# A change to a kernel

A Trainium2 kernel in Tile. Each change is traced through the code before it is run; then its result is given, and at the end why.

## The inputs

From the reference program:

~~~python
D_MODEL = 1024
BATCH = 1
SEQ = 256
DEPTH = 2
N_MIXERS = 2
HEAD_DIM = 64
N_HEADS = D_MODEL // HEAD_DIM
MIX_WIDTH = N_HEADS * HEAD_DIM
N_KV_A = max(1, N_HEADS // 8)
N_KV_B = max(1, N_HEADS // 4)
WINDOW = 128
MOBA_BLOCK = 256
MOBA_TOPK = 3
MOBA_Q_CHUNK = 16
ROPE_THETA = 10000.0
NORM_EPS = 1e-5
NEG = -1e30
N_LAYERS_A = (DEPTH + 1) // 2
N_LAYERS_B = DEPTH // 2
IN_A = 2 * MIX_WIDTH + 2 * N_KV_A * HEAD_DIM
IN_B = 2 * MIX_WIDTH + 2 * N_KV_B * HEAD_DIM
kernel_name = "hybrid_swa_sink_moba_gated"
_drawn_inputs = setup_inputs
def setup_inputs(seed: int = 0) -> dict:
    key = jax.random.key(seed)
    ks = jax.random.split(key, 7)
    x = jax.random.normal(ks[0], (BATCH, SEQ, D_MODEL), jnp.float32)
    norm_g = 1.0 + 0.02 * jax.random.normal(ks[1], (DEPTH, D_MODEL), jnp.float32)
    w_in_a = jax.random.normal(ks[2], (N_LAYERS_A, D_MODEL, IN_A), jnp.float32) * D_MODEL ** -0.5
    sinks_a = jax.random.normal(ks[3], (N_LAYERS_A, N_HEADS), jnp.float32)
    w_in_b = jax.random.normal(ks[4], (N_LAYERS_B, D_MODEL, IN_B), jnp.float32) * D_MODEL ** -0.5
    w_out = jax.random.normal(ks[5], (DEPTH, MIX_WIDTH, D_MODEL), jnp.float32) * MIX_WIDTH ** -0.5
    final_g = 1.0 + 0.02 * jax.random.normal(ks[6], (D_MODEL,), jnp.float32)
    return {"x": x, "norm_g": norm_g, "w_in_a": w_in_a, "sinks_a": sinks_a,
            "w_in_b": w_in_b, "w_out": w_out, "final_g": final_g}
def setup_inputs(seed=0):
    import zlib
    import numpy as np
    out = dict(_drawn_inputs(seed))
    spreads = {}
    factors = {'norm_g': 8.0, 'sinks_a': 3.151, 'final_g': 2.729}
    for name, (base, spread) in spreads.items():
        noise = np.random.default_rng([zlib.crc32(name.encode()), seed]).standard_normal(out[name].shape)
        drawn = base * np.exp(spread * noise) if base else spread * noise
        out[name] = __import__('jax').numpy.asarray(drawn.astype(out[name].dtype))
    for name, factor in factors.items():
        out[name] = (out[name] * factor).astype(out[name].dtype)
    return out
~~~

## The kernel

This version passes the check below.

~~~python
from contextlib import ExitStack
import numpy as np
import concourse.bass as bass
import concourse.tile as tile
from concourse import mybir
from concourse._compat import with_exitstack
F32 = mybir.dt.float32
F32R = mybir.dt.float32r
AF = mybir.ActivationFunctionType
OP = mybir.AluOpType
S, D, H, HD, P = 256, 1024, 16, 64, 128
KT = D // P
T = S // P
KS = 2
EPS = 1e-5
NEG = -1e30
@with_exitstack
def trunk(ctx: ExitStack, tc: tile.TileContext, xT, gv, sinks, consts, wkva, w, outT):
    nc = tc.nc
    const = ctx.enter_context(tc.tile_pool(name="const", bufs=1))
    wp = ctx.enter_context(tc.tile_pool(name="wp", bufs=4))
    act = ctx.enter_context(tc.tile_pool(name="act", bufs=1))
    work = ctx.enter_context(tc.tile_pool(name="work", bufs=2))
    psum = ctx.enter_context(tc.tile_pool(name="psum", bufs=2, space=bass.MemoryType.PSUM))
    h = const.tile([P, KT, S], F32)
    for i in range(2):
        nc.scalar.dma_start(h[:, 4 * i:4 * i + 4], xT[:, 4 * i:4 * i + 4])
    g = const.tile([P, 3, KT], F32)
    nc.scalar.dma_start(g, gv)
    cst = const.tile([P, 896], F32)
    nsink = const.tile([P, H], F32)
    ident = cst[:, 0:128]
    cs = cst[:, 128:384].rearrange("p (c t d) -> p c t d", c=2, t=T)
    mask = {0: cst[:, 640:896], 1: cst[:, 384:640]}
    m0 = cst[:, 768:896]
    chunks = []
    def load(src):
        n = src.shape[-1]
        t = []
        for i in range(KT // KS):
            r = wp.tile([P, KS, n], F32, name="wraw", bufs=4)
            nc.sync.dma_start(r, src[:, KS * i:KS * i + KS])
            t.append(r)
        chunks.append(t)
    def split(j):
        hi, lo = [], []
        for r in chunks[j]:
            n = r.shape[-1]
            a = wp.tile([P, KS, n], F32R, name="whi", bufs=6)
            b = wp.tile([P, KS, n], F32R, name="wlo", bufs=6)
            nc.scalar.activation(a, r, AF.Copy)
            nc.vector.tensor_sub(b, r, a.bitcast(F32))
            for k in range(KS):
                hi.append(a[:, k])
                lo.append(b[:, k])
        return hi, lo
    load(wkva)
    nc.scalar.dma_start(cst, consts)
    nc.scalar.dma_start(nsink, sinks)
    for j in range(w.shape[0]):
        load(w[j])
    ones = const.tile([P, 2], F32)
    nc.vector.memset(ones, 1.0)
    mhalf = const.tile([P, T], F32)
    nc.vector.memset(mhalf, -0.5)
    sink = const.tile([P, H], F32)
    nc.vector.tensor_copy(sink, nsink)
    nc.vector.tensor_scalar(nsink, sink, -1.0, None, op0=OP.mult)
    acc = {}
    def split_h(layer, k):
        hi = act.tile([P, S], F32R, name=f"hh{k}")
        lo = act.tile([P, S], F32R, name=f"hl{k}")
        gc = g[:, layer, k:k + 1]
        nc.scalar.activation(hi, h[:, k], AF.Copy, scale=gc)
        nc.vector.scalar_tensor_tensor(lo, h[:, k], gc, hi.bitcast(F32), op0=OP.mult, op1=OP.subtract)
        return hi, lo
    def square(layer, k):
        if k == 0:
            a = work.tile([P, S], F32, name="acc")
            nc.scalar.activation(a, h[:, k], AF.Square)
            acc[layer] = a
        else:
            q = work.tile([P, S], F32, name="sq")
            nc.scalar.activation(q, h[:, k], AF.Square)
            nc.gpsimd.tensor_add(acc[layer], acc[layer], q)
    def stats(layer):
        a = acc[layer]
        ps = psum.tile([P, T, 2], F32, name="mm", bufs=3)
        for t in range(T):
            nc.tensor.matmul(ps[:, t], a[:, t * P:(t + 1) * P], ones, start=True, stop=True)
        ms = work.tile([P, T], F32, name="ms")
        nc.vector.tensor_scalar(ms, ps[:, :, 0], 1.0 / D, EPS, op0=OP.mult, op1=OP.add)
        r = work.tile([P, T], F32, name="rstd")
        nc.gpsimd.tensor_tensor(r, ms, mhalf, op=OP.pow)
        pr = psum.tile([P, S], F32, name="mm", bufs=3)
        for t in range(T):
            nc.tensor.matmul(pr[:, t * P:(t + 1) * P], r[:, t:t + 1].to_broadcast([P, P]), ident,
                             start=True, stop=True)
        return r, pr
    hs = [(split_h(0, k), square(0, k))[0] for k in range(KT)]
    for layer in range(2):
        nkv = 2 if layer == 0 else 4
        per = H // nkv
        if layer == 0:
            jq, jz, jo = [1, 2], [3, 4], [5, 6]
            jkv = 0
        else:
            jkv, jq, jz, jo = 7, [8, 9], [10, 11], [12, 13]
        def proj(hw, t, n):
            hi, lo = hw
            ps = psum.tile([P, n], F32, name="mm", bufs=3)
            for k in range(KT):
                xh = hs[k][0][:, t * P:(t + 1) * P]
                xl = hs[k][1][:, t * P:(t + 1) * P]
                nc.tensor.matmul(ps, xh, hi[k], start=k == 0, stop=False)
                nc.tensor.matmul(ps, xh, lo[k], start=False, stop=False)
                nc.tensor.matmul(ps, xl, hi[k], start=False, stop=k == KT - 1)
            return ps
        hw = split(jkv)
        pkv = [proj(hw, t, 2 * nkv * HD) for t in range(T)]
        rstd, pr = stats(layer)
        rh = work.tile([P, S], F32, name="rh")
        nc.vector.tensor_scalar(rh, pr, 0.5, None, op0=OP.mult)
        csr = work.tile([P, 2, T, HD], F32, name="csr")
        for t in range(T):
            nc.vector.tensor_scalar(csr[:, :, t], cs[:, :, t], rstd[:, t:t + 1], None, op0=OP.mult)
        def rope(ps, t, n):
            pv = ps.rearrange("p (n d) -> p n d", d=HD)
            t1 = work.tile([P, n, HD], F32, name="t1")
            t2 = work.tile([P, n, HD], F32, name="t2")
            nc.vector.tensor_mul(t1, pv, csr[:, 0, t, None, :].to_broadcast([P, n, HD]))
            nc.vector.tensor_mul(t2, pv, csr[:, 1, t, None, :].to_broadcast([P, n, HD]))
            nc.vector.tensor_sub(t1[:, :, :32], t1[:, :, :32], t2[:, :, 32:])
            nc.vector.tensor_add(t1[:, :, 32:], t1[:, :, 32:], t2[:, :, :32])
            return t1
        vs = act.tile([P, T, nkv, HD], F32, name="vs")
        ks = act.tile([P, nkv, 2, S], F32R, name="ks")
        for t in range(T):
            ps = pkv[t]
            nc.scalar.activation(vs[:, t], ps[:, nkv * HD:].rearrange("p (n d) -> p n d", d=HD), AF.Copy,
                                 scale=rstd[:, t:t + 1])
            kr = rope(ps[:, :nkv * HD], t, nkv)
            kst = work.tile([P, nkv, 3, HD], F32R, name="kst")
            nc.scalar.activation(kst[:, :, 0], kr, AF.Copy)
            nc.vector.tensor_sub(kst[:, :, 1], kr, kst[:, :, 0].bitcast(F32))
            nc.gpsimd.tensor_copy(kst[:, :, 2], kst[:, :, 0].bitcast(F32))
            for n0 in range(0, nkv, 2):
                pt = psum.tile([P, 4, P], F32, name="tr")
                for n in range(2):
                    for f in range(2):
                        nc.tensor.transpose(pt[:, 2 * n + f],
                                            kst[:, n0 + n, f:f + 2].rearrange("p a d -> p (a d)").bitcast(F32), ident)
                nc.scalar.activation(ks[:, n0:n0 + 2, :, t * P:(t + 1) * P],
                                     pt.rearrange("p (n f) s -> p n f s", n=2), AF.Copy)
        gt = [(act.tile([P, S], F32R, name=f"gh{k}"), act.tile([P, S], F32R, name=f"gl{k}")) for k in range(KT)]
        sz = act.tile([P, KT, S], F32, name="sz")
        def q_part(c):
            hw = split(jq[c])
            qs = act.tile([P, 8, S], F32R, name="qs", bufs=2)
            for t in range(T):
                ps = proj(hw, t, 512)
                q = rope(ps, t, 8)
                qst = work.tile([P, 8, 2, HD], F32R, name="qst")
                nc.scalar.activation(qst[:, :, 0], q, AF.Copy)
                nc.gpsimd.tensor_sub(qst[:, :, 1], q, qst[:, :, 0].bitcast(F32))
                for n0 in range(0, 8, 4):
                    pt = psum.tile([P, 4, P], F32, name="tr")
                    for n in range(4):
                        nc.tensor.transpose(pt[:, n],
                                            qst[:, n0 + n].rearrange("p a d -> p (a d)").bitcast(F32), ident)
                    nc.scalar.activation(qs[:, n0:n0 + 4, t * P:(t + 1) * P], pt, AF.Copy)
            return qs
        def attn(c, b, qs):
            nk = (b + 1) * P
            mx = work.tile([P, 8], F32, name="mx")
            nm = work.tile([P, 8], F32, name="nm")
            rs = work.tile([P, 8], F32, name="rs")
            pT = [work.tile([P, 8, P], F32, name=f"pT{kt}") for kt in range(b + 1)]
            es = work.tile([P, 8], F32, name="es")
            for q4 in range(2):
                sm = work.tile([P, 4, nk], F32, name="sm")
                hsl = slice(4 * q4, 4 * q4 + 4)
                for n0 in range(0, 4, 2):
                    sc = psum.tile([P, 2, S], F32, name="sc")
                    for n in range(2):
                        hd = 4 * q4 + n0 + n
                        kv = (8 * c + hd) // per
                        for f in range(2):
                            nc.tensor.matmul(sc[:, n], qs[:, hd, b * P:(b + 1) * P], ks[:, kv, f],
                                             start=f == 0, stop=f == 1)
                    for n in range(2):
                        hd = 4 * q4 + n0 + n
                        nc.vector.tensor_tensor_reduce(
                            out=sm[:, n0 + n], in0=sc[:, n, :nk], in1=m0 if b == 0 else mask[layer], scale=1.0,
                            scalar=-3e38, op0=OP.add, op1=OP.max, accum_out=mx[:, hd:hd + 1])
                if layer == 0:
                    ns = nsink[:, 8 * c + 4 * q4:8 * c + 4 * q4 + 4]
                    nc.vector.scalar_tensor_tensor(nm[:, hsl], mx[:, hsl], -0.125, ns, op0=OP.mult, op1=OP.min)
                    nc.vector.tensor_add(es[:, hsl], nm[:, hsl], sink[:, 8 * c + 4 * q4:8 * c + 4 * q4 + 4])
                    nc.scalar.activation(es[:, hsl], es[:, hsl], AF.Exp)
                else:
                    nc.vector.tensor_scalar(nm[:, hsl], mx[:, hsl], -0.125, None, op0=OP.mult)
                for n in range(4):
                    hd = 4 * q4 + n
                    nc.scalar.activation(sm[:, n], sm[:, n], AF.Exp, bias=nm[:, hd:hd + 1], scale=0.125,
                                         accum_out=rs[:, hd:hd + 1])
                if layer == 0:
                    nc.vector.tensor_add(rs[:, hsl], rs[:, hsl], es[:, hsl])
                ri = work.tile([P, 4], F32, name="ri")
                nc.vector.reciprocal(ri, rs[:, hsl])
                nc.gpsimd.tensor_mul(sm, sm, ri[:, :, None].to_broadcast([P, 4, nk]))
                for kt in range(b + 1):
                    pt = psum.tile([P, 4, P], F32, name="tr")
                    for n in range(4):
                        nc.tensor.transpose(pt[:, n], sm[:, n, kt * P:(kt + 1) * P], ident)
                    if kt == 0:
                        nc.scalar.activation(pT[kt][:, hsl], pt, AF.Copy)
                    else:
                        nc.vector.tensor_copy(pT[kt][:, hsl], pt)
            po = psum.tile([P, 4, P], F32, name="o", bufs=1)
            nv = 8 // per if per < 8 else 1
            for v in range(nv):
                kv = (8 * c) // per + v
                np_ = 4 // nv
                for par in range(2):
                    for kt in range(b + 1):
                        nc.tensor.matmul(po[64 * par:64 * par + 64, v * np_:(v + 1) * np_], vs[:, kt, kv],
                                         pT[kt][:, v * per + par:(v + 1) * per:2], start=kt == 0, stop=kt == b)
            return po
        def zproj(c):
            hi, lo = split(jz[c])
            for f in range(4):
                ps = psum.tile([P, S], F32, name="mm", bufs=3)
                for k in range(KT):
                    wh = hi[k][:, f * P:(f + 1) * P]
                    wl = lo[k][:, f * P:(f + 1) * P]
                    nc.tensor.matmul(ps, wh, hs[k][0], start=k == 0, stop=False)
                    nc.tensor.matmul(ps, wh, hs[k][1], start=False, stop=False)
                    nc.tensor.matmul(ps, wl, hs[k][0], start=False, stop=k == KT - 1)
                z = work.tile([P, S], F32, name="z")
                th = work.tile([P, S], F32, name="th")
                nc.vector.tensor_mul(z, ps, rh)
                nc.scalar.activation(th, z, AF.Tanh)
                nc.vector.scalar_tensor_tensor(sz[:, 4 * c + f], th, 1.0, z, op0=OP.add, op1=OP.mult)
        def gate(c, b, po):
            gf = work.tile([P, 4, P], F32, name="gf")
            sl = slice(b * P, (b + 1) * P)
            nc.vector.tensor_mul(gf, po, sz[:, 4 * c:4 * c + 4, sl])
            for f in range(4):
                gh, gl = gt[4 * c + f]
                nc.scalar.activation(gh[:, sl], gf[:, f], AF.Copy)
                nc.vector.tensor_sub(gl[:, sl], gf[:, f], gh[:, sl].bitcast(F32))
        qs0 = q_part(0)
        qs1 = q_part(1)
        po = attn(0, 0, qs0)
        zproj(0)
        gate(0, 0, po)
        po = attn(0, 1, qs0)
        gate(0, 1, po)
        zproj(1)
        for b in range(T):
            po = attn(1, b, qs1)
            gate(1, b, po)
        nhs = []
        for c in range(2):
            hi, lo = split(jo[c])
            for f in range(4):
                dt = 4 * c + f
                ps = psum.tile([P, S], F32, name="mm", bufs=3)
                for k in range(KT):
                    wh = hi[k][:, f * P:(f + 1) * P]
                    wl = lo[k][:, f * P:(f + 1) * P]
                    nc.tensor.matmul(ps, wh, gt[k][0], start=k == 0, stop=False)
                    nc.tensor.matmul(ps, wh, gt[k][1], start=False, stop=False)
                    nc.tensor.matmul(ps, wl, gt[k][0], start=False, stop=k == KT - 1)
                nc.vector.tensor_add(h[:, dt], h[:, dt], ps)
                if layer == 0:
                    nhs.append(split_h(1, dt))
                square(layer + 1, dt)
        hs = nhs
    rstd, pr = stats(2)
    rb = work.tile([P, S], F32, name="rh")
    nc.vector.tensor_copy(rb, pr)
    for k in range(KT):
        o = act.tile([P, S], F32, name="of", tag=f"hh{k}")
        nc.vector.scalar_tensor_tensor(o, h[:, k], g[:, 2, k:k + 1], rb, op0=OP.mult, op1=OP.mult)
        nc.sync.dma_start(outT[:, k], o)
def _constants():
    pos = np.arange(S, dtype=np.float32)
    inv = (10000.0 ** (-np.arange(0, HD, 2) / HD)).astype(np.float32)
    ang = pos[:, None] * inv[None, :]
    c, s = np.cos(ang), np.sin(ang)
    tab = np.stack([np.concatenate([c, c], 1), np.concatenate([s, s], 1)])
    tab = tab.reshape(2, T, P, HD).transpose(2, 0, 1, 3).reshape(P, 2 * T * HD)
    i = np.arange(P)[:, None]
    j = np.arange(P)[None, :]
    low = np.where(j <= i, 0.0, NEG)
    upp = np.where(j > i, 0.0, NEG)
    return np.concatenate([np.eye(P), tab, np.zeros((P, P)), low, upp, low], 1).astype(np.float32)
def kernel(x, norm_g, w_in_a, sinks_a, w_in_b, w_out, final_g):
    import concourse.bacc as bacc
    from concourse.bass_utils import run_bass_kernel_spmd
    def pack(a):
        return a.reshape(KT, P, -1, 512).transpose(2, 1, 0, 3)
    def feat(a):
        return a.reshape(-1, KT, P).transpose(2, 0, 1)
    x, norm_g, w_in_a, sinks_a, w_in_b, w_out, final_g = map(
        np.asarray, (x, norm_g, w_in_a, sinks_a, w_in_b, w_out, final_g))
    wa, wb = w_in_a[0], w_in_b[0]
    arrays = {
        "xT": x[0].T.reshape(KT, P, S).transpose(1, 0, 2),
        "gv": np.concatenate([feat(norm_g), feat(final_g)], 1),
        "sinks": np.broadcast_to(sinks_a, (P, H)),
        "consts": _constants(),
        "wkva": wa[:, 1024:1280].reshape(KT, P, 256).transpose(1, 0, 2),
        "w": np.concatenate([pack(wa[:, :1024]), pack(wa[:, 1280:]), pack(w_out[0]), pack(wb[:, 1024:1536]),
                             pack(wb[:, :1024]), pack(wb[:, 1536:]), pack(w_out[1])]),
    }
    arrays = {k: np.ascontiguousarray(v) for k, v in arrays.items()}
    nc = bacc.Bacc("TRN2", target_bir_lowering=False, num_devices=1)
    args = [nc.dram_tensor(k, v.shape, mybir.dt.from_np(v.dtype), kind="ExternalInput").ap()
            for k, v in arrays.items()]
    args.append(nc.dram_tensor("outT", (P, KT, S), F32, kind="ExternalOutput").ap())
    with tile.TileContext(nc) as tc:
        trunk(tc, *args)
    r = run_bass_kernel_spmd(nc, [arrays], core_ids=[0])
    o = r.results[0]["outT"]
    return np.ascontiguousarray(o.transpose(1, 0, 2).reshape(D, S).T)[None]
~~~

## The check

Each version is built for the chip and then run in the instruction-level simulator with its race detector on. The run must end, and the outputs must be finite and agree with the reference within bounds. A version can fail by a data race, a semaphore race, a deadlock, NaN or inf, wrong values, a read of memory that it has not written, or a refusal by the build. The simulator fills memory that was never written with NaN and refuses most reads of bytes that still belong to an earlier tile. Tile gives a tile its slot at its first write; tiles of one tag take their slots in the order in which the code first writes them, while other ready work may be reordered; a deadlock over slots is found when the kernel is built.

## Change 1, to the kernel above

~~~diff
--- before.py
+++ after.py
@@ -1,4 +1,4 @@
-from contextlib import ExitStack
+from contextlib import ExitStack, contextmanager
 import numpy as np
 import concourse.bass as bass
 import concourse.tile as tile
@@ -12,6 +12,8 @@
 KT = D // P
 T = S // P
 KS = 2
+PRI = dict(skv=-8, kv=1, sq0=2, q0=5, sz0=8, z0=30, a00=20, a01=22, sq1=10, q1=40, a10=42, a11=44, sz1=41, z1=50,
+           so0=48, o0=60, so1=61, o1=70)
 EPS = 1e-5
 NEG = -1e30
 @with_exitstack
@@ -22,11 +24,17 @@
     act = ctx.enter_context(tc.tile_pool(name="act", bufs=1))
     work = ctx.enter_context(tc.tile_pool(name="work", bufs=2))
     psum = ctx.enter_context(tc.tile_pool(name="psum", bufs=2, space=bass.MemoryType.PSUM))
+    @contextmanager
+    def at(p):
+        old = tc.cur_priority
+        tc.cur_priority = int(p * 1000)
+        yield
+        tc.cur_priority = old
     h = const.tile([P, KT, S], F32)
-    for i in range(2):
-        nc.scalar.dma_start(h[:, 4 * i:4 * i + 4], xT[:, 4 * i:4 * i + 4])
     g = const.tile([P, 3, KT], F32)
     nc.scalar.dma_start(g, gv)
+    for i in range(4):
+        nc.scalar.dma_start(h[:, 2 * i:2 * i + 2], xT[:, 2 * i:2 * i + 2])
     cst = const.tile([P, 896], F32)
     nsink = const.tile([P, H], F32)
     ident = cst[:, 0:128]
@@ -75,19 +83,18 @@
         nc.vector.scalar_tensor_tensor(lo, h[:, k], gc, hi.bitcast(F32), op0=OP.mult, op1=OP.subtract)
         return hi, lo
     def square(layer, k):
-        if k == 0:
-            a = work.tile([P, S], F32, name="acc")
-            nc.scalar.activation(a, h[:, k], AF.Square)
-            acc[layer] = a
+        q = work.tile([P, S], F32, name="sq", bufs=4)
+        nc.scalar.activation(q, h[:, k], AF.Square)
+        if k < 6 and k % 3:
+            nc.gpsimd.tensor_add(acc[layer][-1], acc[layer][-1], q)
         else:
-            q = work.tile([P, S], F32, name="sq")
-            nc.scalar.activation(q, h[:, k], AF.Square)
-            nc.gpsimd.tensor_add(acc[layer], acc[layer], q)
+            acc.setdefault(layer, []).append(q)
     def stats(layer):
         a = acc[layer]
         ps = psum.tile([P, T, 2], F32, name="mm", bufs=3)
         for t in range(T):
-            nc.tensor.matmul(ps[:, t], a[:, t * P:(t + 1) * P], ones, start=True, stop=True)
+            for i in range(len(a)):
+                nc.tensor.matmul(ps[:, t], a[i][:, t * P:(t + 1) * P], ones, start=i == 0, stop=i == len(a) - 1)
         ms = work.tile([P, T], F32, name="ms")
         nc.vector.tensor_scalar(ms, ps[:, :, 0], 1.0 / D, EPS, op0=OP.mult, op1=OP.add)
         r = work.tile([P, T], F32, name="rstd")
@@ -97,7 +104,9 @@
             nc.tensor.matmul(pr[:, t * P:(t + 1) * P], r[:, t:t + 1].to_broadcast([P, P]), ident,
                              start=True, stop=True)
         return r, pr
-    hs = [(split_h(0, k), square(0, k))[0] for k in range(KT)]
+    hs = [split_h(0, k) for k in range(KT)]
+    for k in range(KT):
+        square(0, k)
     for layer in range(2):
         nkv = 2 if layer == 0 else 4
         per = H // nkv
@@ -116,7 +125,9 @@
                 nc.tensor.matmul(ps, xh, lo[k], start=False, stop=False)
                 nc.tensor.matmul(ps, xl, hi[k], start=False, stop=k == KT - 1)
             return ps
-        hw = split(jkv)
+        with at(100 * layer + PRI["skv"]):
+            hw = split(jkv)
+        tc.cur_priority = int(1000 * (100 * layer + PRI["kv"]))
         pkv = [proj(hw, t, 2 * nkv * HD) for t in range(T)]
         rstd, pr = stats(layer)
         rh = work.tile([P, S], F32, name="rh")
@@ -155,7 +166,8 @@
         gt = [(act.tile([P, S], F32R, name=f"gh{k}"), act.tile([P, S], F32R, name=f"gl{k}")) for k in range(KT)]
         sz = act.tile([P, KT, S], F32, name="sz")
         def q_part(c):
-            hw = split(jq[c])
+            with at(B + PRI["sq%d" % c]):
+                hw = split(jq[c])
             qs = act.tile([P, 8, S], F32R, name="qs", bufs=2)
             for t in range(T):
                 ps = proj(hw, t, 512)
@@ -228,20 +240,22 @@
                                          pT[kt][:, v * per + par:(v + 1) * per:2], start=kt == 0, stop=kt == b)
             return po
         def zproj(c):
-            hi, lo = split(jz[c])
-            for f in range(4):
-                ps = psum.tile([P, S], F32, name="mm", bufs=3)
-                for k in range(KT):
-                    wh = hi[k][:, f * P:(f + 1) * P]
-                    wl = lo[k][:, f * P:(f + 1) * P]
-                    nc.tensor.matmul(ps, wh, hs[k][0], start=k == 0, stop=False)
-                    nc.tensor.matmul(ps, wh, hs[k][1], start=False, stop=False)
-                    nc.tensor.matmul(ps, wl, hs[k][0], start=False, stop=k == KT - 1)
-                z = work.tile([P, S], F32, name="z")
-                th = work.tile([P, S], F32, name="th")
-                nc.vector.tensor_mul(z, ps, rh)
-                nc.scalar.activation(th, z, AF.Tanh)
-                nc.vector.scalar_tensor_tensor(sz[:, 4 * c + f], th, 1.0, z, op0=OP.add, op1=OP.mult)
+            with at(B + PRI["sz%d" % c]):
+                hi, lo = split(jz[c])
+            with at(B + PRI["z%d" % c]):
+                for f in range(4):
+                    ps = psum.tile([P, S], F32, name="mm", bufs=3)
+                    for k in range(KT):
+                        wh = hi[k][:, f * P:(f + 1) * P]
+                        wl = lo[k][:, f * P:(f + 1) * P]
+                        nc.tensor.matmul(ps, wh, hs[k][0], start=k == 0, stop=False)
+                        nc.tensor.matmul(ps, wh, hs[k][1], start=False, stop=False)
+                        nc.tensor.matmul(ps, wl, hs[k][0], start=False, stop=k == KT - 1)
+                    z = work.tile([P, S], F32, name="z")
+                    th = work.tile([P, S], F32, name="th")
+                    nc.vector.tensor_mul(z, ps, rh)
+                    nc.scalar.activation(th, z, AF.Tanh)
+                    nc.vector.scalar_tensor_tensor(sz[:, 4 * c + f], th, 1.0, z, op0=OP.add, op1=OP.mult)
         def gate(c, b, po):
             gf = work.tile([P, 4, P], F32, name="gf")
             sl = slice(b * P, (b + 1) * P)
@@ -250,34 +264,43 @@
                 gh, gl = gt[4 * c + f]
                 nc.scalar.activation(gh[:, sl], gf[:, f], AF.Copy)
                 nc.vector.tensor_sub(gl[:, sl], gf[:, f], gh[:, sl].bitcast(F32))
-        qs0 = q_part(0)
-        qs1 = q_part(1)
-        po = attn(0, 0, qs0)
+        B = 100 * layer
+        def outp(c, last):
+            with at(B + PRI["so%d" % c]):
+                hi, lo = split(jo[c])
+            with at(B + PRI["o%d" % c]):
+                for dt in range(KT):
+                    ps = psum.tile([P, S], F32, name="mm", bufs=3)
+                    c0 = (dt % 4) * P
+                    for k in range(4):
+                        wh = hi[2 * k + dt // 4][:, c0:c0 + P]
+                        wl = lo[2 * k + dt // 4][:, c0:c0 + P]
+                        gh, gl = gt[4 * c + k]
+                        nc.tensor.matmul(ps, wh, gh, start=k == 0, stop=False)
+                        nc.tensor.matmul(ps, wh, gl, start=False, stop=False)
+                        nc.tensor.matmul(ps, wl, gh, start=False, stop=k == 3)
+                    nc.vector.tensor_add(h[:, dt], h[:, dt], ps)
+                    if last:
+                        if layer == 0:
+                            nhs.append(split_h(1, dt))
+                        square(layer + 1, dt)
+        def attn_c(c, qs):
+            for b in range(T):
+                with at(B + PRI["a%d%d" % (c, b)]):
+                    gate(c, b, attn(c, b, qs))
+        nhs = []
+        with at(B + PRI["q0"]):
+            qs0 = q_part(0)
         zproj(0)
-        gate(0, 0, po)
-        po = attn(0, 1, qs0)
-        gate(0, 1, po)
+        attn_c(0, qs0)
+        with at(B + PRI["q1"]):
+            qs1 = q_part(1)
         zproj(1)
-        for b in range(T):
-            po = attn(1, b, qs1)
-            gate(1, b, po)
-        nhs = []
-        for c in range(2):
-            hi, lo = split(jo[c])
-            for f in range(4):
-                dt = 4 * c + f
-                ps = psum.tile([P, S], F32, name="mm", bufs=3)
-                for k in range(KT):
-                    wh = hi[k][:, f * P:(f + 1) * P]
-                    wl = lo[k][:, f * P:(f + 1) * P]
-                    nc.tensor.matmul(ps, wh, gt[k][0], start=k == 0, stop=False)
-                    nc.tensor.matmul(ps, wh, gt[k][1], start=False, stop=False)
-                    nc.tensor.matmul(ps, wl, gt[k][0], start=False, stop=k == KT - 1)
-                nc.vector.tensor_add(h[:, dt], h[:, dt], ps)
-                if layer == 0:
-                    nhs.append(split_h(1, dt))
-                square(layer + 1, dt)
+        attn_c(1, qs1)
+        outp(0, False)
+        outp(1, True)
         hs = nhs
+    tc.cur_priority = 300000
     rstd, pr = stats(2)
     rb = work.tile([P, S], F32, name="rh")
     nc.vector.tensor_copy(rb, pr)
@@ -302,6 +325,8 @@
     from concourse.bass_utils import run_bass_kernel_spmd
     def pack(a):
         return a.reshape(KT, P, -1, 512).transpose(2, 1, 0, 3)
+    def pack_out(a):
+        return a.reshape(2, 4, P, 1024).transpose(0, 2, 1, 3).reshape(2, P, KT, 512)
     def feat(a):
         return a.reshape(-1, KT, P).transpose(2, 0, 1)
     x, norm_g, w_in_a, sinks_a, w_in_b, w_out, final_g = map(
@@ -313,8 +338,8 @@
         "sinks": np.broadcast_to(sinks_a, (P, H)),
         "consts": _constants(),
         "wkva": wa[:, 1024:1280].reshape(KT, P, 256).transpose(1, 0, 2),
-        "w": np.concatenate([pack(wa[:, :1024]), pack(wa[:, 1280:]), pack(w_out[0]), pack(wb[:, 1024:1536]),
-                             pack(wb[:, :1024]), pack(wb[:, 1536:]), pack(w_out[1])]),
+        "w": np.concatenate([pack(wa[:, :1024]), pack(wa[:, 1280:]), pack_out(w_out[0]), pack(wb[:, 1024:1536]),
+                             pack(wb[:, :1024]), pack(wb[:, 1536:]), pack_out(w_out[1])]),
     }
     arrays = {k: np.ascontiguousarray(v) for k, v in arrays.items()}
     nc = bacc.Bacc("TRN2", target_bir_lowering=False, num_devices=1)
~~~

### Trace

1. Hunks in diff order.
- A `PRI` table and `at(p)`, which sets `tc.cur_priority`.
- `h` is loaded by four DMAs after `g`, instead of two before it.
- `square`: tag `sq` gets bufs=4, and `acc[layer]` becomes a list.
- `stats`: one accumulating matmul group over that list.
- `hs` and the squares become two loops.
- `split(jkv)` and the kv part get priorities.
- `q_part` and `zproj` get priorities, with `B` as a free name.
- `outp` replaces the output loop, with K halved per call and `h` added to twice.
- The call order becomes q0, z0, attention 0, q1, z1, attention 1, outp 0, outp 1.
- `pack_out` replaces `pack` for both `w_out` matrices.

2. Loads of `h`. The slices are `2*i:2*i+2` for i=0..3, giving 0:2, 2:4, 4:6 and 6:8. All eight k are written, and each destination matches its source slice. `split_h(0, 0)` reads `h[:, 0]` and `g`, both written by DMAs earlier in the code, and Tile adds the waits. Nothing is left unwritten.

3. `square`. Does `sq` with four slots hold what stays alive? k=0 appends (slot 0 held). k=1 and k=2 satisfy `k < 6 and k % 3`; they are added into `[-1]` and then freed. k=3 appends (held). k=4 and k=5 are added and freed. k=6 and k=7 append. Four tiles are held at the end and at most two transients are live with two held ones, so four slots suffice. The next layer's squares come after `stats(layer)` in the code, whose matmuls release the four. All eight squares are counted once.

4. `stats`. For each t, i runs 0..3 into `ps[:, t]`, with start at i=0 and stop at i=3. Group t=0 is finished before t=1 opens. The PSUM page of the Trainium skill says a `first_mm` clears the bits of the whole bank but not the data, so the finished t=0 columns keep their values. Operands stay F32 in SBUF. This part is sound.

5. `B`. `q_part` and `zproj` read `B`, which is assigned at `B = 100 * layer` before `qs0 = q_part(0)`. The name is bound at the call. `at` is a generator with a yield and restores the old value; no exception path matters. `nhs = []` also precedes `outp`.

6. `pack_out`. The 1024x1024 matrix is reshaped to (c=2, k=4, p, 1024), transposed to (c, p, k, 1024), then reshaped to (2, P, 8, 512). Index 2k+half holds columns 512*half onward of row block 4c+k. `hi[2 * k + dt // 4][:, c0:c0 + P]` with `c0 = (dt % 4) * P` gives dt=0: index 0, columns 0:128; dt=5, k=2: index 5, columns 128:256, which is matrix column 640. That is output block 5. The partner is `gt[4 * c + k]`, matching row block 4c+k. The values are right.

7. `outp` accumulation. Each dt has 12 matmuls, with start at k=0 and stop at k=3. `h[:, dt]` receives the c=0 half, then the c=1 half. `split_h` and `square` run only when `last`, after the second add. Writes of `hh{k}` for layer 1 reuse bufs=1 slots last read by `zproj(1)` and `q_part(1)`, which come earlier in the code. No cycle appears there.

8. Order of weights. Does the moved `q_part(1)` agree with the loads? `load(wkva)` and `for j in range(w.shape[0]): load(w[j])` are unchanged. Each load makes four `wraw` tiles (`KT // KS` = 4), and tag `wraw` has bufs=4. So exactly one chunk is resident if none of its tiles is released, and chunks are first written in the order 0, 1, 2, 3, 4, and so on.
The indices are unchanged too: `jq, jz, jo = [1, 2], [3, 4], [5, 6]`. The old call order split 0, 1, 2, 3, 4, 5, 6. The new one is `q_part(0)` = 1, `zproj(0)` = 3, `q_part(1)` = 2, `zproj(1)` = 4.

9. First trips by slot. Chunk 0 fills wraw slots 0..3. `split(0)` reads them into four `whi` and four `wlo` tiles (six slots each), and they are released. Chunk 1 fills the four slots and `split(1)` takes two free `whi` slots, then two more once the kv projections release theirs. All four chunk 1 tiles are released, and chunk 2 fills wraw slots 0..3.
Next in `whi` order comes `split(3)`, first tile. Its activation reads `chunks[3][0]`. That tile's DMA needs a wraw slot held by `chunks[2][0]`, or by another chunk 2 tile. Those are released only after the activation and the subtraction of `split(2)`.

10. Can `split(2)` go first? Its `a` and `b` share tags `whi` and `wlo` with `split(3)`, and tiles of one tag are first written in code order. In the code `zproj(0)` stands before `q_part(1)`, so the first `whi` of `split(2)` must follow all four of `split(3)`. Priorities do not help: sz0=8 is ahead of sq1=10, and a priority orders ready work only. The cycle is: split(3) activation -> load of chunk 3 -> release of chunk 2 -> split(2) activation -> split(3) activation. It depends on neither timing nor the number of free `whi` slots.

11. Could chunk 3 find a slot elsewhere? `wraw` bufs stays 4, and chunk 2 has exactly four tiles, all loaded before chunk 3. No slot remains. Layer 1 has the same inversion with 8, 10, 9, 11 but is never reached.

12. kv holds two tiles, `ps` a third, and `pr` takes the slot released once `ms` is written. Later users follow code order and, layer 1's kv tiles aside, are each drained by one engine. Tags `tr`, `sc` and `o` keep their code order inside `attn`. No additional fault arises there.

13. Weighing. The arithmetic changes, the new packing and the `sq` lifetimes all close. The cycle of steps 9 and 10 is certain on every schedule and would be met at build time, when slots are assigned, before any value is computed. The forecast is a deadlock over the `wraw` and `whi`/`wlo` slots.

Verdict before the run: it deadlocks (chance of passing: 4 in 100).

### Result

The version deadlocked.

~~~text
DeadlockException: Deadlock detected!
Tile wraw_105 (needed by I-106, InstDMACopy from kernel.py::50) is waiting for a slot of tag 'wraw' (without tag= or offset=, a tile's tag is its name) of pool 'wp' (bufs=4); all of that tag's slots are held by wraw_101, wraw_103, wraw_97, wraw_99.
Tile o_801 (needed by I-802, InstMatmult from kernel.py::239) is waiting for a slot of tag 'o' (without tag= or offset=, a tile's tag is its name) of pool 'psum' (bufs=1); all of that tag's slots are held by o_706.
If the tiles on a line above must be live at the same time, raise bufs= for their tag or give some of them another tag.
  line 349, in kernel: with tile.TileContext(nc) as tc:
~~~

## Trying a fix

Steps 9 and 10 found this cycle: `wraw_105` opens chunk 3, and `wraw_97` to `wraw_103` are chunk 2. `o_801` is a consequence: `o_706` waits for its gate, which needs `zproj(0)`. Loads must follow the new split order; layer 1 needs the same swap.

~~~diff
--- before.py
+++ after.py
@@ -66,5 +66,5 @@
     nc.scalar.dma_start(cst, consts)
     nc.scalar.dma_start(nsink, sinks)
-    for j in range(w.shape[0]):
+    for j in (0, 2, 1, 3, 4, 5, 6, 7, 9, 8, 10, 11, 12):
         load(w[j])
     ones = const.tile([P, 2], F32)
@@ -112,8 +112,8 @@
         per = H // nkv
         if layer == 0:
-            jq, jz, jo = [1, 2], [3, 4], [5, 6]
+            jq, jz, jo = [1, 3], [2, 4], [5, 6]
             jkv = 0
         else:
-            jkv, jq, jz, jo = 7, [8, 9], [10, 11], [12, 13]
+            jkv, jq, jz, jo = 7, [8, 10], [9, 11], [12, 13]
         def proj(hw, t, n):
             hi, lo = hw
~~~

Chunks are now loaded and split in one order, 0 to 13, so each `wraw` release precedes the next need. The thirteen indices name every packed block once, and no buffer grows. In `stats`, group t=1 must not open before the last matmul of t=0; Tile keeps these matmuls, all into one bank of `ps`, in code order. The unchanged kernel has comparable groups in `po`, so this weighs little. Chance of passing: 86 in 100.

The patched version passed the check.

The run confirms the cure for the check: splits and loads now agree in both layers, and the later tags bring no further deadlock. It does not prove the layer 1 swap alone; the patched version was not run on a chip. No order is added and no part of the change is given up. The printed tuple replaces `w.shape[0]`, so it must be edited if the packing changes.

## Why change 1 failed

The rule comes from the check's statement: tiles of one tag are first written in code order. A `wraw` slot is freed only after its readers, so with room for one chunk in the tag, the splits must come in load order.

Before the change the calls `q_part(0)`, `q_part(1)`, `zproj(0)`, `zproj(1)` split chunks 1, 2, 3, 4, which is the order of the loads, and layer 1 did the same with 8, 9, 10, 11.

On a chip. The build stops while the instructions are being ordered, so no program exists and nothing reaches a chip.

The trace in hindsight. Steps 8 to 10 decided it, and step 11 closed the last way out; they hold. Step 12 cleared tag `o`, and its line in the message was a result of the stuck `zproj(0)`, since the patched version leaves that tag alone and passes. The pass also supports steps 3 to 7: the four `sq` slots, the matmul group in `stats`, `pack_out` and the two additions into `h` all stand unchanged in the patched version. The inversion that step 11 named for layer 1 was not run separately; the patched version removes it as well.

To carry over. When a change reorders the consumers of data prefetched through a rotating tag, list load order beside consumption order and compare any inversion with the tag's bufs, since priorities did not lift the code order of first writes within a tag here.
